# A change to a kernel

A Trainium2 kernel in raw Bass for eight cores. Each change is traced through the code before it is run; then its result is given, and at the end why.

## The inputs

From the reference program:

~~~python
D_MODEL = 1024
BATCH = 8
SEQ = 2048
DEPTH = 2
MIX_WIDTH = D_MODEL
POOL_WIDTH = D_MODEL // 4
POOL_WINDOWS = (2, 4, 8, 16)
POOL_GROUPS = len(POOL_WINDOWS)
POOL_GROUP_DIM = POOL_WIDTH // POOL_GROUPS
RET_WIDTH = (MIX_WIDTH - POOL_WIDTH) // 2
RET_HEADS = 4
RET_DV = RET_WIDTH // RET_HEADS
RET_DK = RET_DV // 2
RET_CHUNK = 128
ROPE_BASE = 10000.0
GLA_WIDTH = MIX_WIDTH - POOL_WIDTH - RET_WIDTH
GLA_HEADS = 4
GLA_DV = GLA_WIDTH // GLA_HEADS
GLA_DK = GLA_DV // 2
GLA_CHUNK = 64
GLA_GATE_RANK = 16
GLA_GATE_TAU = 16.0
D_FF = 2816
CONV_WIDTH = 3
EPS = 1e-6
IN_SPLITS = (POOL_WIDTH,
             RET_HEADS * RET_DK, RET_HEADS * RET_DK, RET_WIDTH, RET_WIDTH,
             GLA_HEADS * GLA_DK, GLA_HEADS * GLA_DK, GLA_WIDTH, GLA_GATE_RANK, GLA_WIDTH)
D_IN = (POOL_WIDTH + 2 * RET_HEADS * RET_DK + 2 * RET_WIDTH
        + 2 * GLA_HEADS * GLA_DK + 2 * GLA_WIDTH + GLA_GATE_RANK)
def setup_inputs(seed: int = 0) -> dict:
    key = jax.random.key(seed)
    ks = jax.random.split(key, 20)
    L, D, F = DEPTH, D_MODEL, D_FF
    nrm = jax.random.normal
    x = nrm(ks[0], (BATCH, SEQ, D), jnp.float32)
    c = nrm(ks[1], (BATCH, D), jnp.float32)
    offsets = jax.random.randint(ks[2], (BATCH, 1), 0, 4096, dtype=jnp.int32)
    positions = (jnp.arange(SEQ, dtype=jnp.int32)[None, :] + offsets).astype(jnp.int32)
    ada_w = nrm(ks[3], (L, D, 6 * D), jnp.float32) * 0.02
    ada_b = nrm(ks[4], (L, 6 * D), jnp.float32) * 0.02
    norm1_g = 1.0 + 0.1 * nrm(ks[5], (L, D), jnp.float32)
    w_in = nrm(ks[6], (L, D, D_IN), jnp.float32) * D ** -0.5
    pool_w = nrm(ks[7], (L, POOL_GROUPS, POOL_GROUP_DIM, POOL_GROUP_DIM), jnp.float32) * POOL_GROUP_DIM ** -0.5
    pool_scale = 1.0 + 0.1 * nrm(ks[8], (L, POOL_WIDTH), jnp.float32)
    gla_wa2 = nrm(ks[9], (L, GLA_GATE_RANK, GLA_HEADS * GLA_DK), jnp.float32) * GLA_GATE_RANK ** -0.5
    gla_ba = 0.1 * nrm(ks[10], (L, GLA_HEADS * GLA_DK), jnp.float32)
    gla_norm_g = 1.0 + 0.1 * nrm(ks[11], (L, GLA_WIDTH), jnp.float32)
    w_out = nrm(ks[12], (L, MIX_WIDTH, D), jnp.float32) * MIX_WIDTH ** -0.5
    norm2_g = 1.0 + 0.1 * nrm(ks[13], (L, D), jnp.float32)
    w_up = nrm(ks[14], (L, D, 2 * F), jnp.float32) * D ** -0.5
    conv_w = nrm(ks[15], (L, CONV_WIDTH, 2 * F), jnp.float32) * CONV_WIDTH ** -0.5
    conv_b = 0.02 * nrm(ks[16], (L, 2 * F), jnp.float32)
    w_down = nrm(ks[17], (L, F, D), jnp.float32) * F ** -0.5
    final_g = 1.0 + 0.1 * nrm(ks[18], (D,), jnp.float32)
    return {"x": x, "c": c, "positions": positions, "ada_w": ada_w, "ada_b": ada_b,
            "norm1_g": norm1_g, "w_in": w_in, "pool_w": pool_w, "pool_scale": pool_scale,
            "gla_wa2": gla_wa2, "gla_ba": gla_ba, "gla_norm_g": gla_norm_g, "w_out": w_out,
            "norm2_g": norm2_g, "w_up": w_up, "conv_w": conv_w, "conv_b": conv_b,
            "w_down": w_down, "final_g": final_g}
~~~

## The kernel

This version passes the check below. Parts that the changes do not touch are left out, as marked.

~~~python
import math
import numpy as np
import concourse.bass as bass
import concourse.mybir as mybir
from concourse.bass_utils import run_bass_kernel_spmd
F32 = mybir.dt.float32; BF16 = mybir.dt.bfloat16; I32 = mybir.dt.int32; U8 = mybir.dt.uint8
ALU = mybir.AluOpType; AF = mybir.ActivationFunctionType
AX = mybir.AxisListType
D = 1024; T = 2048; KC = 8; DIN = 2576; DFF = 2816; NJ = 22
EPS = 1e-6
COLS = {}
_o = 0
# ... lines 13 to 49 left out
def host_consts():
# ... lines 51 to 56 left out
    def put(tab, dst, key, arr):
        o, n = tab[key]
        dst[:, o:o + n] = arr
# ... lines 60 to 106 left out
        self.sem = nc.alloc_semaphore(name)
        self.n = 0
    def up(self, ins, by=1):
        ins.then_inc(self.sem, by)
        self.n += by
        return self.n
def build(nc):
# ... lines 114 to 133 left out
    RLIM = 212832
    arena = nc.alloc_sbuf_tensor("arena", [128, RLIM], U8)
# ... lines 136 to 139 left out
    ps = [ps01[:, 0:512], ps01[:, 512:1024], ps23[:, 0:512], ps23[:, 512:1024], ps45[:, 0:512], ps45[:, 512:1024], ps6[:, :], ps7[:, :]]
    PAIR = [ps01, ps23, ps45]
    class Bump:
        def __init__(self, base, limit): self.o = base; self.limit = limit
        def alloc(self, nbytes, dt, pat=None, **kw):
            assert self.o + nbytes <= self.limit, (self.o, nbytes, self.limit)
            a = arena[:, self.o:self.o + nbytes].bitcast(dt)
            self.o += (nbytes + 31) // 32 * 32
            return a.rearrange(pat, **kw) if pat else a
    X = arena[:, 0:65536].bitcast(F32).rearrange("p (b k t) -> p b k t", b=8, k=KC)
    def xrows(m, t0, w_):
        if w_ > 256:
            return X[:, t0 // 256:(t0 + w_) // 256, m, :]
        return X[:, t0 // 256, m, t0 % 256:t0 % 256 + w_]
    CB = Bump(65536, RLIM)
# ... lines 155 to 159 left out
    modT = CB.alloc(2 * 48 * 4, F32, "p (l j) -> p l j", l=2)
    a12 = CB.alloc(2 * 2 * 8 * 4, F32, "p (l s k) -> p l s k", l=2, s=2)
# ... lines 162 to 164 left out
    onesb = CB.alloc(128 * 2, BF16)
# ... lines 166 to 186 left out
    spb = CB.alloc(4 * 64 * 4, F32, "p (h d) -> p h d", h=4)
    gaT = CB.alloc(256 * 2, BF16)
    wa2b = CB.alloc(192 * 2, BF16)
    PWblk = CB.alloc(2 * 128 * 2, BF16, "p (a c) -> p a c", a=2)
    halo = CB.alloc(2 * 44 * 4, F32, "p (i c) -> p i c", i=2)
    halc = CB.alloc(2 * 44 * 4, F32, "p (i c) -> p i c", i=2)
    RA = CB.o
    RBB = RA + 45056
    RC = RBB + 61952
    MA = Bump(RA, RBB)
    Win = MA.alloc(KC * DIN * 2, BF16, "p (k c) -> p k c", k=KC)
# ... lines 198 to 204 stand in the diff
    NY = Bump(yo, RA + KC * DIN * 2)
    xn2 = NY.alloc(KC * 256 * 4, F32, "p (k t) -> p k t", k=KC)
    sq2 = NY.alloc(KC * 256 * 2, BF16, "p (k t) -> p k t", k=KC)
    wdx = [arena[:, RA + 5632 * i:RA + 5632 * (i + 1)].bitcast(BF16).rearrange("p (j c) -> p j c", j=NJ) for i in range(5)]
    assert RA + 5632 * 5 <= yo
    MB = Bump(RBB, RC)
    Wout = MB.alloc(KC * D * 2, BF16, "p (k c) -> p k c", k=KC)
    yT = MB.alloc(2 * KC * 256 * 2, BF16, "p (s k t) -> p s k t", s=2, k=KC)
    F = MB.alloc(2 * 384 * 4, F32, "p (s a c i) -> p s a c i", s=2, a=2, c=8)
    rotA = MB.alloc(384 * 4, F32, "p (c f i) -> p c f i", c=8, f=2)
    rotB = MB.alloc(384 * 4, F32, "p (c f i) -> p c f i", c=8, f=2)
    kT = MB.alloc(4 * 128 * 2, BF16, "p (q t) -> p q t", q=4)
    v = MB.alloc(768 * 2, BF16)
    sg = MB.alloc(2 * 768 * 4, F32, "p (s c) -> p s c", s=2)
    STm = MB.alloc(8 * 128 * 2, BF16, "p (h t) -> p h t", h=8)
    R = MB.alloc(4 * 96 * 4, F32, "p (q v) -> p q v", q=4)
    tmpR = MB.alloc(4 * 96 * 4, F32, "p (q v) -> p q v", q=4)
    Rbf = MB.alloc(2 * 4 * 96 * 2, BF16, "p (s q v) -> p s q v", s=2, q=4)
    G = MB.alloc(2 * 4 * 4, F32, "p (s q) -> p s q", s=2)
    sqO = MB.alloc(768 * 4, F32)
    ss = MB.alloc(8 * 4, F32); lnss = MB.alloc(8 * 4, F32); rs8 = MB.alloc(8 * 4, F32)
# ... lines 226 to 231 stand in the diff
    modlo = [arena[:, RBB + 34816 + 4096 * i:RBB + 36864 + 4096 * i].bitcast(BF16).rearrange("p (k c) -> p k c", k=8) for i in range(4)]
    FBB = Bump(RBB, RC)
    actb = FBB.alloc(NJ * 1024 * 2, BF16, "p (j t) -> p j t", j=NJ)
    wd = [FBB.alloc(NJ * 128 * 2, BF16, "p (j c) -> p j c", j=NJ) for i in range(3)]
    MC = Bump(RC, RLIM)
    hT = MC.alloc(2 * KC * 256 * 2, BF16, "p (s k t) -> p s k t", s=2, k=KC)
# ... lines 238 to 243 stand in the diff
    adar = [RM.alloc(D * 4, F32) for i in range(3)]
    modsum = RM.alloc(48 * 4, F32)
    TB_ = Bump(nb0, nb0 + 8192)
    posf = TB_.alloc(16 * 4, F32)
    ang = TB_.alloc(384 * 4, F32, "p (t i) -> p t i", t=16)
    ang2 = TB_.alloc(384 * 4, F32, "p (t i) -> p t i", t=16)
    kf = TB_.alloc(384 * 4, F32, "p (t i) -> p t i", t=16)
    rrs = TB_.alloc(384 * 4, F32, "p (t i) -> p t i", t=16)
    MODPS = lambda i: ps[7][:, 384 + i:385 + i]
    d_tab = Tally(nc, "d_tab"); d_cols = Tally(nc, "d_cols"); d_cbt = Tally(nc, "d_cbt")
# ... lines 254 to 263 left out
    def sems(text):
        return [Tally(nc, n) for n in text.split()]
    (p_mod, p_st, p_ga, p_sc, p_gl, p_wo, p_cs, p_ds, p_o, p_qkr, p_v, p_u, p_qkg, p_pool, p_tr, p_gr, p_pm, p_gg, p_yt,
     p_n2st, p_up, p_dn, p_ost) = sems(
        "p_mod p_st p_ga p_sc p_gl p_wo p_cs p_ds p_o p_qkr p_v p_u p_qkg p_pool p_tr p_gr p_pm p_gg p_yt "
        "p_n2st p_up p_dn p_ost")
    (a_crow, a_am, a_c, a_hi, a_trig, a_sq, a_ln, a_rstd, a_ga, a_e1, a_spb, a_eb, a_sqo, a_v, a_ls, a_rs, a_u, a_pool, a_sgr, a_pm, a_sgg,
     a_n2sq, a_n2ln, a_n2rs, a_y, a_silu, a_osq, a_oln, a_ors) = sems(
        "a_crow a_am a_c a_hi a_trig a_sq a_ln a_rstd a_ga a_e1 a_spb a_eb a_sqo a_v a_ls a_rs a_u a_pool a_sgr a_pm a_sgg "
        "a_n2sq a_n2ln a_n2rs a_y a_silu a_osq a_oln a_ors")
    (v_cst, v_cp, v_lo, v_trig, v_ch, v_mod, v_der, v_zero, v_gc, v_mk, v_x, v_tmp, v_rb, v_rot, v_ss, v_qkg, v_y1, v_y, v_tr, v_h, v_yt,
# ... lines 275 to 281 stand in the diff
    QN = (0, 32, 32)
    def mods(l, t):
        a = QN[l] + 3 * (t + 1)
        return range(a, min(a + 3, QN[l + 1])) if t >= -1 else range(0)
    def n_wu(J):
        return 16 * (J // 3 + 1)
    def n_wd(r, m):
        return 16 * ((3, 3, 2)[m % 3] * r + m // 3 + 1)
    def in_t(t): return 0 <= t < 16
    def in_c(t): return 0 <= t + 1 < 16
# ... lines 292 to 294 left out
    def n_wo(l, t, b):
        return 32 * l + (2 * (t - 2) + b + 1 if t >= 2 else 0)
    def n_x(l, t, b):
        return 2 * n_wo(l, t, b)
    T6 = ps[6].bitcast(BF16).rearrange("p (q t) -> p q t", q=8)
    Y7 = ps[7][:, 0:384].bitcast(BF16).rearrange("p (i t) -> p i t", i=6)
    O01 = ps01[:, :].rearrange("p (b c) -> p b c", b=2)[:, :, 0:384]
    V23 = ps23[:, :].rearrange("p (b c) -> p b c", b=2)[:, :, 0:384]
    WSC = (0, 1, 5, 6, 7)
    FBW = (256, 256, 256, 256, 256, 256, 256, 128)
# ... lines 305 to 311 stand in the diff
                e.wait_ge(a_am.sem, i - 2)
            d_adar[i % 3].up(e.dma_start(out=adar[i % 3], in_=ada_t[i]), 16)
    def sp_program():
        e = nc.sync
        d_cols.up(e.dma_start(out=cols, in_=cols_d), 16)
        d_tab.up(e.dma_start(out=posi, in_=pos_d), 16)
        d_tab.up(e.dma_start(out=ctab, in_=ctab_d), 16)
        for jc in range(16):
            if jc >= 8:
                e.wait_ge(v_lo.sem, jc - 7)
            d_mod32[jc % 8].up(e.dma_start(out=modring32[jc % 8], in_=ada_w[0, jc]), 16)
        e.wait_ge(d_win.sem, 128)
        for l in range(2):
            if l == 1:
                sp_adar(e)
                e.wait_ge(p_dn.sem, 32); e.wait_ge(v_dn.sem, 32)
            if l == 0:
                e.wait_ge(p_mod.sem, 16)
            for i, k in enumerate(WSC):
                if l == 0 and i in (2, 4):
                    sp_x(e, i // 2 + 1)
                e.wait_ge(g_wo.sem, nn(5 * l + i - 1))
# ... lines 334 to 346 left out
        d_cbt.up(e.dma_start(out=cbt, in_=cbt_d), 16)
# ... lines 348 to 357 left out
        d_win.up(e.dma_start(out=Win[:, k, :], in_=wiv[:, k, :]), 16)
# ... lines 359 to 362 left out
        d_small.up(e.dma_start(out=wa2b[0:16, :], in_=gla_wa2[l]), 16)
        d_small.up(e.dma_start(out=wa2b[32:33, :], in_=gla_ba[l:l + 1, :]), 16)
# ... lines 365 to 369 left out
    def pool_wu(e, J):
        l, j = J // 44, J % 22
        if J % 44 < 3:
            e.wait_ge(p_gg.sem, 16 * (l + 1))
        else:
            e.wait_ge(p_up.sem, 2 * J - 4)
        d_wu[J % 3].up(e.dma_start(out=wu[:, J % 3].rearrange("p k c -> p (k c)"), in_=w_up[l, j]), 16)
    def pool_wd(e, r, m):
        dst, sem = (wd[m % 3], d_wd[m % 3]) if r < 3 or m < 3 else (wdx[m - 3], d_wdx[m - 3])
        sem.up(e.dma_start(out=dst.rearrange("p j c -> p (j c)"), in_=w_down[r // 2, m]), 16)
    def pool_mixer(e, l):
        if l == 0:
            e.wait_ge(p_mod.sem, 16)
        else:
            e.wait_ge(p_dn.sem, 32); e.wait_ge(v_dn.sem, 32)
        for i in range(QN[l], min(QN[l] + 3, QN[l + 1])):
            pool_mod(e, i)
        for k in (2, 3, 4):
            d_wout.up(e.dma_start(out=Wout[:, k, :], in_=w_out[l][k * 128:(k + 1) * 128, :]), 16)
        e.memset(R, 0.0)
        g_zero.up(e.memset(Rbf[:, 0], 0.0))
        if l == 0:
            e.wait_ge(d_tab.sem, 32); e.wait_ge(a_trig.sem, 2)
            pool_iter(e, l, -4)
            pool_iter(e, l, -3)
        for t in range(-2, 18):
            pool_iter(e, l, t)
# ... lines 397 to 409 stand in the diff
        par = (t + 1) % 2
        if 0 <= t + 2 < 16:
            e.wait_ge(v_rb.sem, nn(n))
            g_F.up(e.tensor_tensor(F[:, t % 2], cstab[:, t + 2].unsqueeze(2).broadcast_to([128, 2, 8, 24]),
                                   fac.unsqueeze(1).unsqueeze(3).broadcast_to([128, 2, 8, 24]), ALU.mult))
        if st_duo(t - 1) is not None:
# ... lines 416 to 427 stand in the diff
        if in_c(t):
            e.wait_ge(v_rot.sem, n + 1); e.wait_ge(v_qkg.sem, n + 1); e.wait_ge(p_ds.sem, nn(n))
            for a in range(2):
                ins = e.tensor_copy(kpad[:, 4 * a:4 * a + 4, :].rearrange("p (b h) d -> p b (h d)", h=2).rearrange("p b (x d) -> p b x d", d=64)[:, :, 0:4:3, 0:48],
                                    qkt[:, 8 * a + 4:8 * a + 8, 0:48].rearrange("p (b h) d -> p b h d", h=2))
            g_kp.up(ins)
        if -1 <= t <= 1:
            for i in ((0, 1), (2, 3), (4,))[t + 1]:
                k = WSC[i]
                sc = col(("pscale", l), k, 1) if k < 2 else col(("gng", l), k - 5, 1)
                e.wait_ge(d_wst[i % 2].sem, 16 * ((3, 2)[i % 2] * l + i // 2 + 1))
                g_wo.up(e.tensor_scalar(Wout[:, k, :], wst[i % 2], sc, None, ALU.mult))
    def pool_am(e, i):
        e.wait_ge(d_adar[i % 3].sem, 16 * (i // 3 + 1))
        if i == 0:
            e.wait_ge(a_crow.sem, 1)
        g_am.up(e.tensor_tensor(adar[i % 3], adar[i % 3], crow, ALU.mult))
    def pool_ffn(e, l):
# ... lines 446 to 453 stand in the diff
                if J + 3 < 44 * (l + 1):
                    pool_wu(e, J + 3)
                e.wait_ge(a_silu.sem, J + 1)
# ... lines 457 to 462 stand in the diff
                e.wait_ge(p_up.sem, 88); e.wait_ge(g_act.sem, 44)
            if r == 3:
                e.wait_ge(p_up.sem, 176)
            for m in range(8):
                if m + 3 < 8:
                    if r < 3:
                        e.wait_ge(p_dn.sem, 16 * r + 2 * m + 2)
                    pool_wd(e, r, m + 3)
                if hf == 0 and m < 4:
                    pool_n2(e, l, 4 + m)
# ... lines 473 to 497 left out
    def pe_mixer(e, l):
        if l == 0:
            e.wait_ge(v_cp.sem, 2)
            for jc in range(16):
                e.wait_ge(v_lo.sem, jc + 1)
                pe_mod_split(e, ps[7][:, 2 * jc:2 * jc + 2], modhi[jc % 4], modlo[jc % 4])
            e.wait_ge(v_cst.sem, 1)
            pe_iter(e, l, -4)
            pe_iter(e, l, -3)
        else:
# ... lines 508 to 524 stand in the diff
            ins = e.matmul(ps[bank][:, 0:c1 - c0], hT[:, c // 2 % 2, k, 128 * (c % 2):128 * (c % 2) + 128], Win[:, k, c0:c1],
                           start=(k == 0), stop=(k == KC - 1))
        if done is not None:
            done.up(ins)
    def pe_wo(e, l, t, b):
        m0 = 4 * (t % 2) + 2 * b
        for i in range(2):
            for k in range(KC):
                ins = e.matmul(ps[4 + b][:, 256 * i:256 * i + 256], Wout[:, k, (m0 + i) * 128:(m0 + i + 1) * 128],
                               yT[:, (t - 2) // 2 % 2, k, :], start=(k == 0), stop=(k == KC - 1))
        p_wo.up(ins)
# ... lines 536 to 541 left out
    def pe_iter(e, l, t):
# ... lines 543 to 545 left out
        if in_t(t):
            e.wait_ge(v_tr.sem, g + 1)
            e.wait_ge(v_y1.sem, g)
# ... lines 549 to 557 left out
        if in_w(t):
            du = (t - 2) // 2
            if t == 2:
                e.wait_ge(d_wout.sem, 48 * (l + 1)); e.wait_ge(g_wo.sem, 5 * (l + 1))
            e.wait_ge(v_yt.sem, 16 * l + 2 * du + 2); e.wait_ge(a_pm.sem, 16 * l + 2 * du + 2)
# ... lines 563 to 565 left out
            e.wait_ge(a_pm.sem, 16 * l + min(t, 16))
            if not in_c(t):
                e.wait_ge(v_x.sem, n_x(l, t - 1, 0))
# ... lines 569 to 577 left out
        if in_t(t):
            e.wait_ge(v_yt.sem, nn(g))
            e.wait_ge(a_v.sem, g + 1); e.wait_ge(g_kp.sem, g + 1)
# ... lines 581 to 586 left out
            if t == 0:
                e.wait_ge(g_zero.sem, l + 1)
            else:
                e.wait_ge(g_rbf.sem, g)
# ... lines 591 to 593 left out
                ins = e.matmul(o, qz[:, h // 2, h % 2, :], Rbf[:, t % 2, h // 2, :], start=False, stop=True)
            p_o.up(ins)
        if in_c(t):
            if t == -1:
                e.wait_ge(d_win.sem, 128 * (l + 1)); e.wait_ge(d_cbt.sem, 16)
            e.wait_ge(v_h.sem, 8 * l + c // 2 + 1)
            e.wait_ge(v_x.sem, n_x(l, t - 1, 1))
            if ga_duo(t - 1) is not None:
                e.wait_ge(a_ga.sem, 8 * l + ga_duo(t - 1) + 1)
            e.wait_ge(v_rb.sem, n)
            pe_proj(e, c, 256, 640, 5, p_qkr)
# ... lines 605 to 610 stand in the diff
            pe_proj(e, c, 0, 256, 6, p_u)
            e.wait_ge(v_x.sem, n_x(l, t, 0))
            e.wait_ge(v_qkg.sem, n); e.wait_ge(a_pm.sem, nn(g))
            if st_duo(t - 1) is not None:
                e.wait_ge(a_ln.sem, 8 * l + st_duo(t - 1) + 1)
            pe_proj(e, c, 1408, 1792, 4, p_qkg)
        if in_w(t):
            e.wait_ge(v_rb.sem, 16 * l + min(c, 15) + 1)
            e.wait_ge(v_x.sem, n_x(l, t - 1, 1))
            pe_wo(e, l, t, 1)
        if in_t(t):
            e.wait_ge(v_tmp.sem, g + 1); e.wait_ge(a_u.sem, g + 1)
            for a in range(2):
                for b in range(2):
                    gr = 2 * a + b
                    o = ps[7][:, 128 * a:128 * a + 128]
                    if t == 0:
                        ins = e.matmul(o, upad[:, 0, 128 * gr:128 * gr + 128], Pfirst[:, gr, :], start=(b == 0), stop=(b == 1))
                    else:
# ... lines 630 to 635 stand in the diff
                ins = e.transpose(T6[:, q, :], qkt[:, 2 * q:2 * q + 2, :], ident)
            p_tr.up(ins)
            e.wait_ge(a_v.sem, n + 1)
            pe_proj(e, c, 1024, 1408, 2, p_gr)
        if in_t(t):
            e.wait_ge(v_y.sem, g + 1); e.wait_ge(a_pool.sem, g + 1)
            for i in range(6):
                ins = e.transpose(Y7[:, i, :], ybuf[:, 128 * i:128 * i + 128], ident)
            p_yt.up(ins)
            e.wait_ge(a_pm.sem, g); e.wait_ge(v_x.sem, n_x(l, t, 0))
            for a in range(2):
                ins = e.matmul(ps[4][:, 256 + 128 * a:384 + 128 * a], PWblk[:, a, :], pooledT[:, a, :], start=True, stop=True)
            p_pm.up(ins)
        if in_c(t):
            pe_proj(e, c, 2192, 2576, 3, p_gg)
        if ga_duo(t) is not None:
            if t == -2:
                e.wait_ge(d_win.sem, 128 * (l + 1))
            e.wait_ge(v_h.sem, 8 * l + ga_duo(t) + 1)
            e.wait_ge(v_x.sem, n_x(l, t, 1))
            e.wait_ge(v_rb.sem, nn(n + 1 if in_c(t) else 0))
            for k in range(KC):
                ins = e.matmul(ps[5][:, 0:256], Win[:, k, 2176:2304], hT[:, ga_duo(t) % 2, k, :], start=(k == 0), stop=(k == KC - 1))
            p_ga.up(ins)
        if st_duo(t) is not None:
            e.wait_ge(a_sq.sem, 8 * l + st_duo(t) + 1)
            e.wait_ge(v_qkg.sem, nn(n + 1 if in_c(t) else 0)); e.wait_ge(a_pm.sem, nn(g + 1))
            for k in range(KC):
# ... lines 664 to 670 stand in the diff
            if l == 1 and hf == 1:
                pe_down_last(e)
            else:
                pe_down(e, l, hf)
    def pe_up(e, l, hf, j):
        J = 44 * l + 22 * hf + j
        e.wait_ge(d_wu[J % 3].sem, n_wu(J))
# ... lines 678 to 689 stand in the diff
        for m in range(8):
            e.wait_ge(d_wd[m % 3].sem, n_wd(r, m))
            w = wd[m % 3]
            if m == 0:
                e.wait_ge(v_dn.sem, 16 * r)
                pe_down_two(e, r, w)
            else:
                for tb in range(2):
                    e.wait_ge(v_dn.sem, 16 * r + 2 * m + tb - 1)
                    for j in range(NJ):
                        ins = e.matmul(ps[6 + tb], w[:, j, :], actb[:, j, 512 * tb:512 * tb + 512], start=(j == 0), stop=(j == NJ - 1))
                    p_dn.up(ins)
            if hf == 0 and m < 4:
                if m == 0:
                    e.wait_ge(v_conv.sem, 44 * r + 44)
                pe_n2(e, l, 4 + m)
# ... lines 706 to 709 left out
    def pe_down_two(e, r, w):
        e.wait_ge(g_act.sem, 22 * r + 20)
        for tb in range(2):
            for j in range(20):
                e.matmul(ps[6 + tb], w[:, j, :], actb[:, j, 512 * tb:512 * tb + 512], start=(j == 0), stop=False)
        e.wait_ge(g_act.sem, 22 * r + 21)
        e.matmul(ps[6], w[:, 20, :], actb[:, 20, 0:512], start=False, stop=False)
        e.wait_ge(g_act.sem, 22 * r + 22)
        p_dn.up(e.matmul(ps[6], w[:, 21, :], actb[:, 21, 0:512], start=False, stop=True))
        for j in (20, 21):
            ins = e.matmul(ps[7], w[:, j, :], actb[:, j, 512:1024], start=False, stop=(j == 21))
        p_dn.up(ins)
# ... lines 722 to 727 left out
    def pe_down_last(e):
        e.wait_ge(v_dn.sem, 48)
        for i in range(32):
# ... lines 731 to 733 left out
            elif i < 8:
# ... lines 735 to 741 left out
            if i == 0:
                e.wait_ge(g_act.sem, 86)
            if i < 2:
                for j in range(20):
                    e.matmul(b[:, 0:w_], w[:, j, :], actb[:, j, c0:c0 + w_], start=(j == 0), stop=False)
                if i == 1:
                    for m2 in range(2):
                        for j in (20, 21):
                            e.wait_ge(g_act.sem, 67 + j)
                            ins = e.matmul(ps[LASTB[m2]], wd[m2][:, j, :], actb[:, j, 0:512], start=False, stop=(j == 21))
                        p_dn.up(ins)
# ... lines 753 to 755 left out
            p_dn.up(ins)
# ... lines 757 to 761 left out
    def pe_final(e, i):
        e.wait_ge(a_osq.sem, i + 1); e.wait_ge(a_oln.sem, i)
        for k in range(KC):
            ins = e.matmul(ps[3][:, 0:FBW[i]], onesb, sq2[:, k, 0:FBW[i]], start=(k == 0), stop=(k == KC - 1))
        p_ost.up(ins)
    def pe_last_stat(e, k0, k1):
        for k in range(k0, k1):
            e.wait_ge(a_osq.sem, 8 + k + 1)
            ins = e.matmul(ps[2][:, 0:128], onesb, sq2[:, k, 0:128], start=(k == 0), stop=(k == KC - 1))
        if k1 == KC:
            p_ost.up(ins)
    def act_program():
# ... lines 774 to 777 left out
        for jc in range(16):
            if jc == 2:
                for i in range(2):
                    d_xin[i].up(e.dma_start(out=X[:, i].rearrange("p k t -> p (k t)"), in_=xT[i]), 16)
# ... lines 782 to 788 left out
                e.wait_ge(v_trig.sem, 2)
                a_trig.up(e.activation(cstab[:, :, 0, :], rrs, AF.Sin))
        for l in range(2):
            act_mixer(e, l)
            act_ffn(e, l)
    def act_mixer(e, l):
        if l == 0:
            e.wait_ge(v_cst.sem, 1); e.wait_ge(a_trig.sem, 2)
            act_iter(e, l, -4)
            act_iter(e, l, -3)
# ... lines 799 to 821 stand in the diff
        a_n2ln.up(e.activation(lnv, ps[3][:, 0:256], AF.Ln, bias=epsc, scale=1.0))
        e.wait_ge(a_n2ln.sem, n + 1)
        a_n2rs.up(e.activation(rstd, lnv, AF.Exp, scale=-0.5))
    def act_iter(e, l, t):
        g = 16 * l + t
        c = t + 1
        n = 16 * l + c
        if st_duo(t - 1) is not None:
# ... lines 830 to 835 stand in the diff
                e.wait_ge(v_zero.sem, 1)
            a_e1.up(e.activation(spb[:, :, 0:48], ps[6][:, 0:192].rearrange("p (h d) -> p h d", h=4), AF.Exp, scale=-1.0))
            e.wait_ge(a_e1.sem, n + 1)
            a_spb.up(e.activation(spb[:, :, 0:48], spb[:, :, 0:48], AF.Ln, bias=onec, scale=1.0))
        if st_duo(t - 1) is not None:
            du = 8 * l + st_duo(t - 1)
            e.wait_ge(a_ln.sem, du + 1); e.wait_ge(g_n1.sem, du)
            a_rstd.up(e.activation(rstd, lnv, AF.Exp, scale=-0.5))
        if in_c(t):
            e.wait_ge(p_cs.sem, n + 1); e.wait_ge(v_qkg.sem, n); e.wait_ge(g_R.sem, nn(n - 1))
# ... lines 846 to 848 left out
        if in_t(t):
            e.wait_ge(p_o.sem, g + 1); e.wait_ge(v_y.sem, g)
            a_sqo.up(e.activation(sqO.rearrange("p (b c) -> p b c", b=2), O01, AF.Square))
# ... lines 852 to 854 left out
        if in_t(t):
            e.wait_ge(v_ss.sem, g + 1); e.wait_ge(a_rs.sem, g)
            a_ls.up(e.activation(lnss, ss, AF.Ln, bias=epsc, scale=1.0 / 96.0))
            e.wait_ge(a_ls.sem, g + 1); e.wait_ge(v_y1.sem, g)
            a_rs.up(e.activation(rs8, lnss, AF.Exp, scale=-0.5))
        if in_c(t):
            e.wait_ge(p_u.sem, n + 1); e.wait_ge(p_pool.sem, nn(g))
            a_u.up(e.copy(upad[:, c % 3].rearrange("p (a x i) -> p a x i", a=2, x=4)[:, :, 0:4:3, :],
                          ps[6][:, 0:256].rearrange("p (a x i) -> p a x i", a=2, x=2)))
        if st_duo(t) is not None:
            du = st_duo(t)
            e.wait_ge(v_h.sem, 8 * l + du)
# ... lines 867 to 875 stand in the diff
            a_sgr.up(e.activation(sg[:, c % 2, 0:384], ps[2][:, 0:384], AF.Silu))
        if in_t(t):
            e.wait_ge(p_pm.sem, g + 1)
            if t == 2:
                e.wait_ge(g_wo.sem, 5 * l + 4)
            if t >= 4:
                e.wait_ge(p_wo.sem, n_wo(l, 2 * (t // 2) - 1, 1))
            a_pm.up(e.copy(yT[:, t // 2 % 2, 0:2, 128 * (t % 2):128 * (t % 2) + 128], ps[4][:, 256:512].rearrange("p (a t) -> p a t", a=2)))
        if in_c(t):
            e.wait_ge(p_gg.sem, n + 1)
            a_sgg.up(e.activation(sg[:, c % 2, 384:768], ps[3][:, 0:384], AF.Silu))
            e.activation(junk, onec, AF.Exp)
        if ga_duo(t) is not None:
            e.wait_ge(p_ga.sem, 8 * l + ga_duo(t) + 1); e.wait_ge(p_gl.sem, nn(n + 1 if in_c(t) else 0))
            a_ga.up(e.copy(gaT[0:16, :], ps[5][0:16, 0:256]))
    def act_ffn(e, l):
        e.wait_ge(p_wo.sem, 32 * (l + 1)); e.wait_ge(v_x.sem, 64 * (l + 1)); e.wait_ge(g_rbf.sem, 16 * (l + 1))
        if l == 0:
            e.wait_ge(d_crow.sem, 16)
# ... lines 895 to 901 stand in the diff
                    act_silu(e, 22 * r + j - 1)
                act_evac(e, l, hf, j, 1)
                if l == 0 and j > 1:
                    act_am(e, 26 * hf + j - 2)
            act_silu(e, 22 * r + 21)
            if l == 0:
                act_am(e, 26 * hf + 20)
                act_am(e, 26 * hf + 21)
            e.wait_ge(g_act.sem, 22 * r + 22)
            if hf == 0:
                e.wait_ge(v_dn.sem, 16 * r)
                for du in range(4, 8):
                    act_n2sq(e, l, du)
                    act_n2rs(e, l, du)
# ... lines 916 to 918 left out
            elif l == 0:
# ... lines 920 to 926 left out
    def act_evac(e, l, hf, j, q):
        J = 44 * l + 22 * hf + j
        u = 2 * J + q; ch = 22 * q + j
        e.wait_ge(p_up.sem, u + 1)
        e.wait_ge(g_act.sem, nn(J - 1))
        if hf == 0:
            e.copy(halo[:, :, ch], PAIR[u % 3][:, 1022:1024])
        a_y.up(e.activation(Y[:, j % 2, q, :], PAIR[u % 3][:, :], AF.Identity, bias=col(("cb", l), ch, 1), scale=col(("cw", l), 88 + ch, 1)))
    def act_am(e, i):
        e.wait_ge(g_am.sem, i + 1)
# ... lines 937 to 940 left out
    def act_final(e, i):
# ... lines 942 to 944 left out
        a_osq.up(e.activation(sq2[:, :, 0:w_], X[:, i, :, 0:w_], AF.Square))
# ... lines 946 to 948 left out
        a_ors.up(e.activation(rstd[:, 0:w_], lnv[:, 0:w_], AF.Exp, scale=-0.5))
    def act_last(e):
        for m in range(KC):
            e.wait_ge(v_dn.sem, 72 + m + 1)
            a_osq.up(e.activation(sq2[:, m, 0:128], xrows(m, 1920, 128), AF.Square))
# ... lines 954 to 956 left out
        a_ors.up(e.activation(rstd[:, 0:128], lnv[:, 0:128], AF.Exp, scale=-0.5))
        e.wait_ge(v_ob.sem, 10)
        d_outb.up(e.dma_start(out=outT[7, :, 1536:2048], in_=ob[:, 0, 512:1024]), 16)
        e.wait_ge(d_outb.sem, 16)
    def pool_last(e):
        GF = col("gf")
        e.wait_ge(d_out[0].sem, 16 * 4)
        for m in range(KC):
            e.wait_ge(v_dn.sem, 72 + m + 1)
            g_last.up(e.tensor_scalar(ob[:, 0, 128 * m:128 * m + 128], xrows(m, 1920, 128), GF[:, m:m + 1], None, ALU.mult))
    def dve_last(e):
        e.wait_ge(a_ors.sem, 9); e.wait_ge(g_last.sem, KC)
        for h in range(2):
            o = ob[:, 0, 512 * h:512 * h + 512].rearrange("p (k t) -> p k t", k=4)
            v_ob.up(e.tensor_tensor(o, o, rstd[:, 0:128].unsqueeze(1).broadcast_to([128, 4, 128]), ALU.mult))
    def dve_program():
# ... lines 973 to 976 left out
        v_cst.up(e.memset(onesb, 1.0 / 1024.0))
# ... lines 978 to 1002 left out
    def dve_trig(e):
# ... lines 1004 to 1007 left out
        chain(e, e.tensor_tensor(ang, posf.unsqueeze(2).broadcast_to([128, 16, 24]), invf.unsqueeze(1).broadcast_to([128, 16, 24]), ALU.mult))
        for n, shift in enumerate((0.0, math.pi / 2)):
            chain(e, e.tensor_scalar(ang2, ang, shift, None, ALU.add))
            chain(e, e.tensor_scalar(kf, ang2, 1.0 / (2.0 * math.pi), MAGIC, ALU.mult, ALU.add))
            chain(e, e.tensor_scalar(kf, kf, MAGIC, None, ALU.subtract))
            e.wait_ge(a_trig.sem, n)
            chain(e, e.scalar_tensor_tensor(rrs, kf, -C1, ang2, ALU.mult, ALU.add))
            chain(e, e.scalar_tensor_tensor(rrs, kf, -C2, rrs, ALU.mult, ALU.add))
            v_trig.up(e.tensor_scalar(rrs, rrs, math.pi, -math.pi, ALU.min, ALU.max))
    def mod_finish(e, l, j0, j1, src):
        o, n = COLS[("adab", l)]
        v_mod.up(e.tensor_tensor(modT[:, l, j0:j1], src, cols[:, o + j0:o + j1], ALU.add))
        e.wait_ge(v_mod.sem, v_mod.n)
    def mod_derive(e, l, which):
        sc = modT[:, l, 8:16] if which == 0 else modT[:, l, 32:40]
        g = col(("g1", l)) if which == 0 else col(("g2", l))
        v_der.up(e.scalar_tensor_tensor(a12[:, l, which, :], sc, 1.0, g, ALU.add, ALU.mult))
        e.wait_ge(v_der.sem, v_der.n)
    def dve_mixer(e, l):
        if l == 0:
            e.wait_ge(p_mod.sem, 16)
            mod_finish(e, 0, 0, 16, ps[7][:, 0:32:2])
            v_mod.up(e.tensor_tensor(modT[:, 0, 0:16], ps[7][:, 1:32:2], modT[:, 0, 0:16], ALU.add))
            e.wait_ge(v_mod.sem, v_mod.n)
            mod_derive(e, 0, 0)
            dve_iter(e, l, -4)
            dve_iter(e, l, -3)
        else:
            e.wait_ge(p_dn.sem, 32)
        for s in range(2):
# ... lines 1038 to 1050 stand in the diff
        e.wait_ge(g_n2.sem, n + 1)
        if du < 4:
            e.wait_ge(p_gg.sem, 16 * (l + 1))
# ... lines 1054 to 1060 stand in the diff
        tk = (t - 2) // 2 * 256
        e.wait_ge(p_wo.sem, n_wo(l, t, b))
        for i in range(2):
            xs = xrows(m0 + i, tk, 256)
            v_x.up(e.scalar_tensor_tensor(xs, ps[4 + b][:, 256 * i:256 * i + 256], modT[:, l, 16 + m0 + i:17 + m0 + i], xs, ALU.mult, ALU.add))
    def dve_iter(e, l, t):
        g = 16 * l + t
        c = t + 1
        n = 16 * l + c
        if in_t(t):
            e.wait_ge(p_sc.sem, g + 1)
            v_mk.up(e.tensor_tensor(STm, ps01[:, :].rearrange("p (h t) -> p h t", h=8), causal.unsqueeze(1).broadcast_to([128, 8, 128]), ALU.mult))
        if in_w(t):
            dve_wo(e, l, t, 0)
        if t == -3 or (t >= 0 and ga_duo(t) is not None):
            du = 0 if t == -3 else ga_duo(t)
            e.wait_ge(g_n1.sem, 8 * l + du + 1); e.wait_ge(p_gg.sem, nn(16 * l + 2 * du - 2)); e.wait_ge(p_ga.sem, nn(8 * l + du - 1))
            for k in range(KC):
                ins = e.tensor_scalar(hT[:, du % 2, k, :], xn[:, k, :], a12[:, l, 0, k:k + 1], modT[:, l, k:k + 1], ALU.mult, ALU.add)
            v_h.up(ins)
        if in_t(t):
# ... lines 1082 to 1088 stand in the diff
        if in_c(t):
            pq = ps[5][:, 0:384].rearrange("p (c f i) -> p c f i", c=8, f=2)
            e.wait_ge(p_qkr.sem, n + 1); e.wait_ge(g_F.sem, n + 1); e.wait_ge(v_rot.sem, n)
            e.tensor_tensor(rotA, pq, F[:, c % 2, 0].unsqueeze(2).broadcast_to([128, 8, 2, 24]), ALU.mult)
            v_rb.up(e.tensor_tensor(rotB, pq, F[:, c % 2, 1].unsqueeze(2).broadcast_to([128, 8, 2, 24]), ALU.mult))
            e.wait_ge(v_rb.sem, n + 1); e.wait_ge(p_tr.sem, n); e.wait_ge(g_kp.sem, n)
            e.tensor_tensor(qkt[:, 0:8, 0:24], rotA[:, :, 0, :], rotB[:, :, 1, :], ALU.subtract)
            v_rot.up(e.tensor_tensor(qkt[:, 0:8, 24:48], rotA[:, :, 1, :], rotB[:, :, 0, :], ALU.add))
        if in_t(t):
            e.wait_ge(a_sqo.sem, g + 1)
            v_ss.up(e.tensor_reduce(ss, sqO.rearrange("p (h v) -> p h v", h=8), AX.X, ALU.add))
        if in_t(t):
            e.wait_ge(a_rs.sem, g + 1)
            v_y1.up(e.tensor_tensor(sqO.rearrange("p (b h v) -> p b h v", b=2, h=4), O01.rearrange("p b (h v) -> p b h v", h=4),
                                    rs8.rearrange("p (b h) -> p b h", b=2).unsqueeze(3).broadcast_to([128, 2, 4, 96]), ALU.mult))
        if in_c(t):
            e.wait_ge(p_qkg.sem, n + 1); e.wait_ge(a_eb.sem, n + 1)
            v_qkg.up(e.tensor_tensor(qkt[:, 8:16, 0:48], ps[4][:, 0:384].rearrange("p (c d) -> p c d", c=8), ebn.rearrange("p (c d) -> p c d", c=8), ALU.mult))
        if in_t(t):
            e.wait_ge(v_y1.sem, g + 1); e.wait_ge(a_sgr.sem, g + 1); e.wait_ge(a_sgg.sem, g + 1); e.wait_ge(p_yt.sem, g)
            v_y.up(e.tensor_tensor(ybuf, sqO, sg[:, t % 2], ALU.mult))
# ... lines 1110 to 1118 left out
        if in_t(t):
            e.wait_ge(p_yt.sem, g + 1)
            if t == 2:
                e.wait_ge(g_wo.sem, 5 * l + 4)
# ... lines 1123 to 1125 left out
    def dve_ffn(e, l):
        for hf in range(2):
            r = 2 * l + hf
            for j in range(NJ):
                dve_conv(e, l, hf, j, 0)
                dve_conv(e, l, hf, j, 1)
# ... lines 1132 to 1139 left out
            for m in range(8):
                for tb in range(2):
                    dve_down(e, l, 16 * r + 2 * m + tb, m, 6 + tb, 1024 * hf + 512 * tb, 512)
                if hf == 0 and m == 0:
                    dve_halo(e, l)
                if hf == 0 and 1 <= m < 5:
                    dve_n2(e, l, 3 + m)
                if r == 1 and m == 6:
                    e.wait_ge(a_am.sem, 48)
                    mod_finish(e, 1, 0, 48, modsum)
                    mod_derive(e, 1, 0)
                    dve_iter(e, 1, -4)
                    dve_iter(e, 1, -3)
    def dve_conv(e, l, hf, j, q):
        J = 44 * l + 22 * hf + j
# ... lines 1155 to 1157 left out
        chain(e, e.scalar_tensor_tensor(Yb[:, 1:1024], P[:, 0:1023], col(("cw", l), 44 + ch, 1), Yb[:, 1:1024], ALU.mult, ALU.add))
        if hf == 1:
            e.tensor_tensor(Yb[:, 0:2], Yb[:, 0:2], halc[:, :, ch], ALU.add)
        v_conv.up(e.scalar_tensor_tensor(Yb[:, 2:1024], P[:, 0:1022], col(("cw", l), ch, 1), Yb[:, 2:1024], ALU.mult, ALU.add))
    def dve_halo(e, l):
        c0 = col(("cw", l), 0, 44); c1 = col(("cw", l), 44, 44)
        v_hal.up(e.tensor_tensor(halc[:, 1, :], halo[:, 1, :], c0, ALU.mult))
        v_hal.up(e.tensor_tensor(halc[:, 0, :], halo[:, 0, :], c0, ALU.mult))
        v_hal.up(e.tensor_tensor(halo[:, 1, :], halo[:, 1, :], c1, ALU.mult))
        e.wait_ge(v_hal.sem, 4 * l + 3)
        v_hal.up(e.tensor_tensor(halc[:, 0, :], halc[:, 0, :], halo[:, 1, :], ALU.add))
        e.wait_ge(v_hal.sem, 4 * l + 4)
    def dve_down(e, l, y, m, b, t0, w_):
        xs = xrows(m, t0, w_)
        po = ps[b][:, 0:w_].rearrange("p (b t) -> p b t", b=w_ // 256) if w_ > 256 else ps[b][:, 0:w_]
        e.wait_ge(p_dn.sem, y + 1)
        v_dn.up(e.scalar_tensor_tensor(xs, po, modT[:, l, 40 + m:41 + m], xs, ALU.mult, ALU.add))
    def dve_final(e, i):
# ... lines 1176 to 1179 left out
        for k in range(KC):
            ins = e.scalar_tensor_tensor(ob[:, i % 2, FBW[i] * k:FBW[i] * (k + 1)], X[:, i, k, 0:FBW[i]], GF[:, k:k + 1], rstd[:, 0:FBW[i]], ALU.mult, ALU.mult)
# ... lines 1182 to 1196 left out
~~~

## The check

Each version is built for the chip and then run in the instruction-level simulator with its race detector on. The run must end, and the outputs must be finite and agree with the reference within bounds. A version can fail by a data race, a semaphore race, a deadlock, NaN or inf, wrong values, a read of memory that it has not written, or a refusal by the build. The simulator fills memory that was never written with NaN and refuses most reads of bytes that still belong to an earlier tile.

## Change 1, to the kernel above

~~~diff
--- before.py
+++ after.py
@@ -198,7 +198,7 @@
     rstd = MA.alloc(256 * 4, F32); lnv = MA.alloc(256 * 4, F32)
     ebn = MA.alloc(384 * 4, F32)
     FA = Bump(RA, RBB)
-    h2 = FA.alloc(KC * 1024 * 2, BF16, "p (k t) -> p k t", k=KC)
+    h2 = [FA.alloc(KC * 512 * 2, BF16, "p (k t) -> p k t", k=KC) for i in range(2)]
     wu = FA.alloc(3 * KC * 256 * 2, BF16, "p (s k c) -> p s k c", s=3, k=KC)
     yo = FA.o
     Y = FA.alloc(2 * 2 * 1024 * 4, F32, "p (s q c) -> p s q c", s=2, q=2)
@@ -226,6 +226,7 @@
     ybuf = MB.alloc(768 * 2, BF16)
     pooledT = MB.alloc(256 * 2, BF16, "p (a t) -> p a t", a=2)
     wst = [MB.alloc(4096, F32), yT[:, 1].rearrange("p k t -> p (k t)").bitcast(F32)]
+    h2t = arena[:, MB.o - 4096:MB.o + 4096].bitcast(BF16).rearrange("p (k t) -> p k t", k=KC)
     modring = [MB.alloc(2048, BF16, "p (k c) -> p k c", k=8) for i in range(3)]
     modring32 = [arena[:, RBB + 4096 * i:RBB + 4096 * (i + 1)].bitcast(F32) for i in range(8)]
     modhi = [arena[:, RBB + 32768 + 4096 * i:RBB + 34816 + 4096 * i].bitcast(BF16).rearrange("p (k c) -> p k c", k=8) for i in range(4)]
@@ -238,6 +239,11 @@
     nb0 = MC.o
     xn = MC.alloc(KC * 256 * 4, F32, "p (k t) -> p k t", k=KC)
     sq = arena[:, nb0:nb0 + KC * 256 * 2].bitcast(BF16).rearrange("p (k t) -> p k t", k=KC)
+    nsq = [sq, hT[:, 0], hT[:, 0], sq2]
+    nxn = [xn, xn, xn, xn2]
+    def h2_of(du):
+        half = h2t if du < 2 else h2[du // 2 % 2]
+        return half[:, :, du % 2 * 256:du % 2 * 256 + 256]
     ob = arena[:, RC:RC + 2 * KC * 256 * 4].bitcast(F32).rearrange("p (s c) -> p s c", s=2)
     RM = Bump(RC, RLIM)
     crow = RM.alloc(D * 4, F32)
@@ -275,7 +281,7 @@
      v_n2, v_hal, v_conv, v_dn, v_ob) = sems(
         "v_cst v_cp v_lo v_trig v_ch v_mod v_der v_zero v_gc v_mk v_x v_tmp v_rb v_rot v_ss v_qkg v_y1 v_y v_tr v_h v_yt "
         "v_n2 v_hal v_conv v_dn v_ob")
-    g_am, g_zero, g_F, g_n1, g_R, g_rbf, g_kp, g_wo, g_n2, g_act, g_last = sems("g_am g_zero g_F g_n1 g_R g_rbf g_kp g_wo g_n2 g_act g_last")
+    g_h2, g_am, g_zero, g_F, g_n1, g_R, g_rbf, g_kp, g_wo, g_n2, g_act, g_last = sems("g_h2 g_am g_zero g_F g_n1 g_R g_rbf g_kp g_wo g_n2 g_act g_last")
     def nn(value):
         return max(value, 0)
     MODQ = [(0, 16 + i) for i in range(32)]
@@ -305,7 +311,8 @@
     def sp_x(e, i):
         d_xin[i].up(e.dma_start(out=X[:, i].rearrange("p k t -> p (k t)"), in_=xT[i]), 16)
     def sp_adar(e):
-        e.wait_ge(p_gg.sem, 16); e.wait_ge(v_h.sem, 8); e.wait_ge(p_st.sem, 8); e.wait_ge(p_ga.sem, 8)
+        e.wait_ge(p_gg.sem, 16); e.wait_ge(p_ga.sem, 8)
+        e.wait_ge(p_n2st.sem, 3); e.wait_ge(g_h2.sem, 2); e.wait_ge(v_n2.sem, 1)
         d_crow.up(e.dma_start(out=crow, in_=crow_d.broadcast_to([128, D])), 16)
         for i in range(48):
             if i >= 3:
@@ -397,13 +404,20 @@
             if t == 14:
                 for j in range(3):
                     pool_wu(e, 44 * l + j)
-            if t == 15:
-                for du in range(4):
-                    pool_n2(e, l, du)
     def pool_n2(e, l, du):
         n = 8 * l + du
-        e.wait_ge(a_n2rs.sem, n + 1); e.wait_ge(v_n2.sem, n)
-        g_n2.up(e.tensor_tensor(xn2, X[:, du], rstd.unsqueeze(1).broadcast_to([128, KC, 256]), ALU.mult))
+        e.wait_ge(a_n2rs.sem, n + 1)
+        if du < 3:
+            e.wait_ge(g_h2.sem, 2 * l + du)
+        elif du >= 4:
+            e.wait_ge(v_n2.sem, 6 * l + du - 2)
+        dst = nxn[du] if du < 4 else xn2
+        g_n2.up(e.tensor_tensor(dst, X[:, du], rstd.unsqueeze(1).broadcast_to([128, KC, 256]), ALU.mult))
+    def pool_h2(e, l, du):
+        e.wait_ge(g_n2.sem, 8 * l + du + 1); e.wait_ge(v_der.sem, 2 * l + 2)
+        for k in range(KC):
+            ins = e.tensor_scalar(h2_of(du)[:, k, :], nxn[du][:, k, :], a12[:, l, 1, k:k + 1], modT[:, l, 24 + k:25 + k], ALU.mult, ALU.add)
+        g_h2.up(ins)
     def pool_iter(e, l, t):
         g = 16 * l + t
         n = g + 1
@@ -416,12 +430,18 @@
             du = 8 * l + st_duo(t - 1)
             e.wait_ge(a_rstd.sem, du + 1)
             g_n1.up(e.tensor_tensor(xn, X[:, du % 8], rstd.unsqueeze(1).broadcast_to([128, KC, 256]), ALU.mult))
+        if 13 <= t < 16:
+            pool_n2(e, l, t - 13)
         if in_t(t):
             e.wait_ge(v_tmp.sem, g + 1); e.wait_ge(a_eb.sem, g + 1)
             e.wait_ge(g_rbf.sem, g); e.wait_ge(g_zero.sem, l + 1)
             g_R.up(e.tensor_tensor(R, tmpR, G[:, t % 2].unsqueeze(2).broadcast_to([128, 4, 96]), ALU.mult))
             e.wait_ge(g_R.sem, g + 1); e.wait_ge(p_o.sem, g)
             g_rbf.up(e.tensor_copy(Rbf[:, (t + 1) % 2], R))
+        if t in (13, 14):
+            pool_h2(e, l, t - 13)
+        if t == 15:
+            pool_n2(e, l, 3)
         for i in mods(l, t):
             if i + 3 < QN[l + 1]:
                 pool_mod(e, i + 3)
@@ -446,8 +466,8 @@
         e.wait_ge(p_wo.sem, 32 * (l + 1)); e.wait_ge(v_x.sem, 64 * (l + 1)); e.wait_ge(a_pm.sem, 16 * (l + 1)); e.wait_ge(g_rbf.sem, 16 * (l + 1))
         for hf in range(2):
             r = 2 * l + hf
-            for m in range(3):
-                e.wait_ge(p_dn.sem, 16 * r)
+            e.wait_ge(p_dn.sem, 16 * r)
+            for m in range(1 if hf == 0 else 3):
                 pool_wd(e, r, m)
             for j in range(NJ):
                 J = 22 * r + j
@@ -457,6 +477,10 @@
                 g_act.up(e.tensor_tensor(actb[:, j, :], Y[:, j % 2, 0, :], Y[:, j % 2, 1, :], ALU.mult))
                 if l == 0:
                     pool_am(e, 26 * hf + j)
+            if hf == 0:
+                e.wait_ge(p_up.sem, 88 * l + 44)
+                for m in range(1, 3):
+                    pool_wd(e, r, m)
             if r == 1:
                 e.wait_ge(p_gl.sem, 16); e.wait_ge(p_pm.sem, 16)
                 pool_small(e, 1)
@@ -508,17 +532,15 @@
             e.wait_ge(v_dn.sem, 32)
         for t in range(-2, 18):
             pe_iter(e, l, t)
-            if t == 15:
-                pe_n2(e, l, 0)
-            if t == 16:
-                pe_n2(e, l, 1)
-        pe_n2(e, l, 2)
-        pe_n2(e, l, 3)
+            if 12 <= t < 15:
+                e.wait_ge(a_sgg.sem, 16 * l + t + 2)
+                pe_n2(e, l, t - 12)
     def pe_n2(e, l, du):
         n = 8 * l + du
         e.wait_ge(a_n2sq.sem, n + 1); e.wait_ge(a_n2ln.sem, n)
+        src = nsq[du] if du < 4 else sq2
         for k in range(KC):
-            ins = e.matmul(ps[3][:, 0:256], onesb, sq2[:, k, :], start=(k == 0), stop=(k == KC - 1))
+            ins = e.matmul(ps[3][:, 0:256], onesb, src[:, k, :], start=(k == 0), stop=(k == KC - 1))
         p_n2st.up(ins)
     def pe_proj(e, c, c0, c1, bank, done=None):
         for k in range(KC):
@@ -605,6 +627,8 @@
             if not in_w(t):
                 pe_cs(e, n)
             e.wait_ge(a_sgr.sem, n); e.wait_ge(a_sgg.sem, n)
+            if 13 <= t:
+                e.wait_ge(a_n2ln.sem, 8 * l + t - 12)
             pe_proj(e, c, 640, 1024, 2)
             pe_proj(e, c, 1792, 2176, 3, p_v)
             e.wait_ge(a_eb.sem, n + 1)
@@ -630,6 +654,8 @@
                         e.matmul(o, upad[:, t % 3, 128 * gr:128 * gr + 128], Pcur[:, gr, :], start=(b == 0), stop=False)
                         ins = e.matmul(o, upad[:, (t - 1) % 3, 128 * gr:128 * gr + 128], Pprev[:, gr, :], start=False, stop=(b == 1))
             p_pool.up(ins)
+            if t == 15:
+                pe_n2(e, l, 3)
         if in_c(t):
             e.wait_ge(a_u.sem, n + 1); e.wait_ge(v_rot.sem, n + 1); e.wait_ge(v_qkg.sem, n + 1)
             for q in range(8):
@@ -664,7 +690,6 @@
                 ins = e.matmul(ps[4][:, 0:256], onesb, sq[:, k, :], start=(k == 0), stop=(k == KC - 1))
             p_st.up(ins)
     def pe_ffn(e, l):
-        e.wait_ge(v_x.sem, 64 * (l + 1)); e.wait_ge(a_pm.sem, 16 * (l + 1))
         for hf in range(2):
             for j in range(NJ):
                 pe_up(e, l, hf, j)
@@ -678,12 +703,23 @@
         for q in range(2):
             u = 2 * J + q
             e.wait_ge(v_conv.sem, nn(u - 2))
+            first = hf == 0 and u < 88 * l + 3
+            if first and u % 3 == 0:
+                e.wait_ge(v_y1.sem, 16 * (l + 1))
+            if first and u % 3 == 1:
+                e.wait_ge(a_n2ln.sem, 8 * l + 4); e.wait_ge(a_sgr.sem, 16 * (l + 1))
+            if first and u % 3 == 2:
+                e.wait_ge(v_x.sem, 64 * (l + 1)); e.wait_ge(a_pm.sem, 16 * (l + 1))
             for tb in range(2):
                 if j == 0 and q == 0:
-                    e.wait_ge(v_n2.sem, 8 * l + 4 * hf + 2 * tb + 2)
+                    if hf == 0 and tb == 0:
+                        e.wait_ge(g_h2.sem, 2 * l + 2)
+                    else:
+                        e.wait_ge(v_n2.sem, 6 * l + 4 * hf + 2 * tb)
+                src = h2t if hf == 0 and tb == 0 else h2[tb]
                 for k in range(KC):
                     ins = e.matmul(PAIR[u % 3][:, 512 * tb:512 * tb + 512], wu[:, J % 3, k, 128 * q:128 * q + 128],
-                                   h2[:, k, 512 * tb:512 * tb + 512], start=(k == 0), stop=(k == KC - 1))
+                                   src[:, k, :], start=(k == 0), stop=(k == KC - 1))
             p_up.up(ins)
     def pe_down(e, l, hf):
         r = 2 * l + hf
@@ -799,23 +835,17 @@
         else:
             e.wait_ge(p_dn.sem, 32); e.wait_ge(v_dn.sem, 32)
         for t in range(-2, 18):
-            if t == 15:
-                e.wait_ge(p_gg.sem, 16 * (l + 1)); e.wait_ge(g_n1.sem, 8 * (l + 1))
-                act_n2sq(e, l, 0)
             act_iter(e, l, t)
-            if t == 15:
-                act_n2rs(e, l, 0)
-                act_n2sq(e, l, 1)
-            if t == 16:
-                act_n2rs(e, l, 1)
-                act_n2sq(e, l, 2)
-        act_n2rs(e, l, 2)
-        act_n2sq(e, l, 3)
-        act_n2rs(e, l, 3)
     def act_n2sq(e, l, du):
         n = 8 * l + du
         e.wait_ge(p_n2st.sem, n)
-        a_n2sq.up(e.activation(sq2, X[:, du], AF.Square))
+        if du == 0:
+            e.wait_ge(v_h.sem, 8 * (l + 1))
+        elif du < 3:
+            e.wait_ge(p_gg.sem, 16 * l + 14); e.wait_ge(p_ga.sem, 8 * (l + 1))
+        elif du == 3:
+            e.wait_ge(p_gg.sem, 16 * (l + 1))
+        a_n2sq.up(e.activation(nsq[du] if du < 4 else sq2, X[:, du], AF.Square))
     def act_n2rs(e, l, du):
         n = 8 * l + du
         e.wait_ge(p_n2st.sem, n + 1); e.wait_ge(g_n2.sem, n)
@@ -830,6 +860,10 @@
             du = 8 * l + st_duo(t - 1)
             e.wait_ge(p_st.sem, du + 1); e.wait_ge(a_rstd.sem, du)
             a_ln.up(e.activation(lnv, ps[4][:, 0:256], AF.Ln, bias=epsc, scale=1.0))
+        if 13 <= t < 16:
+            act_n2rs(e, l, t - 13)
+        if t == 15:
+            act_n2sq(e, l, 3)
         if in_c(t):
             e.wait_ge(p_gl.sem, n + 1)
             if t == -1:
@@ -867,9 +901,13 @@
             if l == 0:
                 e.wait_ge(d_xin[du].sem, 16)
             a_sq.up(e.activation(sq, X[:, du], AF.Square))
+        if 12 <= t < 15:
+            act_n2sq(e, l, t - 12)
         if in_t(t):
             e.wait_ge(p_pool.sem, g + 1); e.wait_ge(p_pm.sem, g)
             a_pool.up(e.copy(pooledT, ps[7][:, 0:256].rearrange("p (a t) -> p a t", a=2)))
+        if t == 15:
+            act_n2rs(e, l, 3)
         if in_c(t):
             e.activation(kcol[:, 5:6], onec, AF.Silu)
             e.wait_ge(p_gr.sem, n + 1); e.wait_ge(v_y.sem, nn(n - 1))
@@ -895,7 +933,7 @@
             a_crow.up(e.activation(crow, crow, AF.Silu))
         for hf in range(2):
             r = 2 * l + hf
-            e.wait_ge(v_n2.sem, 8 * l + 4 * hf + 4)
+            e.wait_ge(v_n2.sem, 6 * l + 4 * hf + 2)
             for j in range(NJ):
                 act_evac(e, l, hf, j, 0)
                 if j > 0:
@@ -1038,13 +1076,12 @@
             v_gc.up(e.tensor_copy(G[:, s, 0:2], gamc))
         for t in range(-2, 18):
             dve_iter(e, l, t)
+            if t == 12:
+                mod_derive(e, l, 1)
             if t == 15:
-                mod_derive(e, l, 1)
-                dve_n2(e, l, 0)
+                dve_n2(e, l, 2)
             if t == 16:
-                dve_n2(e, l, 1)
-        dve_n2(e, l, 2)
-        dve_n2(e, l, 3)
+                dve_n2(e, l, 3)
     def dve_n2(e, l, du):
         n = 8 * l + du
         S2 = modT[:, l, 24:32]; A2 = a12[:, l, 1, :]
@@ -1054,7 +1091,7 @@
         else:
             e.wait_ge(p_up.sem, 88 * l + 44)
         for k in range(KC):
-            ins = e.tensor_scalar(h2[:, k, du % 4 * 256:du % 4 * 256 + 256], xn2[:, k, :], A2[:, k:k + 1], S2[:, k:k + 1], ALU.mult, ALU.add)
+            ins = e.tensor_scalar(h2_of(du)[:, k, :], (nxn[du] if du < 4 else xn2)[:, k, :], A2[:, k:k + 1], S2[:, k:k + 1], ALU.mult, ALU.add)
         v_n2.up(ins)
     def dve_wo(e, l, t, b):
         m0 = 4 * (t % 2) + 2 * b
@@ -1082,7 +1119,7 @@
             e.wait_ge(p_ds.sem, g + 1); e.wait_ge(g_R.sem, g); e.wait_ge(g_zero.sem, l + 1)
             if t == 1 and l == 0:
                 mod_finish(e, l, 16, 24, ps[7][:, 384:392])
-            if t == 15:
+            if t == 12:
                 if l == 0:
                     mod_finish(e, l, 24, 48, ps[7][:, 392:416])
             v_tmp.up(e.tensor_tensor(tmpR, ps[7][:, 0:384].rearrange("p (q v) -> p q v", q=4), R, ALU.add))
~~~

### Trace

1. The diff, in order.
 - `h2` becomes two 8192-byte halves. `h2t` is a view over `wst[0]` and the bytes after it.
 - `nsq`, `nxn` and `h2_of` choose the buffers per duo. `g_h2` is a new semaphore.
 - `sp_adar` waits on p_n2st, g_h2 and v_n2 in place of v_h and p_st.
 - Pool: n2 of duos 0-3 moves to t=13..15, and `pool_h2` is new. `wd[1]` and `wd[2]` load late in the first half.
 - PE: n2 statistics move to t=12..15 in ps[3]. The entry wait of `pe_ffn` is split by PSUM pair.
 - ACT: the squares move to t=12..15.
 - DVE: `mod_derive` and the last `mod_finish` move to t=12. v_n2 now counts 6 per layer.

2. Bytes of `h2t`, relative to RBB.
 - Wout ends at 16384, yT 24576, F 27648, rotA 29184, rotB 30720, kT 31744, v 33280, sg 39424, STm 41472, R 43008, tmpR 44544, Rbf 46080, G 46112, sqO 49184.
 - The three 32-byte vectors end at 49280, ybuf 50816, pooledT 51328, wst[0] 55424. `modring` ends at 61568, below 61952.
 - `h2t` is therefore 51328..59520: `wst[0]`, `modring[0]` and `modring[1]`, exactly. Its 8192 bytes equal 8·512·2.
 - `actb` ends at 45056. `wd[0]` is 45056..50688, `wd[1]` 50688..56320, `wd[2]` 56320..61952. Only `wd[1]` and `wd[2]` overlap `h2t`.

3. Are older bytes of `h2t` still in use at t=13?
 - `wst[0]` is read by Pool itself up to t=1.
 - `mods(0,t)` starts at 3(t+1), so slots 30 and 31 fall at t=9. For layer 1 the range is empty.
 - The PE lines that read `modring` are left out. The existing `mod_finish(16,24)` at t=1 needs slots 0..7, and slots 6 and 7 fall at t=1. This agrees with PE using slot i in the iteration `mods` gives, so t=12 follows the last one.
 - `pool_h2` waits `v_der` at `2 * l + 2`. DVE raises that after its p_ds wait at t=12, and PE matmuls complete in program order. This closes.
 - v_der counts: layer 0 gives 1 then 2; layer 1 gives 3 in `dve_ffn`, then 4. The threshold matches.

4. Are later writers of `h2t` held?
 - `wd[1]` and `wd[2]` in the first half come after `e.wait_ge(p_up.sem, 88 * l + 44)`, when every first-half read is done.
 - In the second half PE reads only `h2[0]` and `h2[1]`.
 - The layer-1 `wst` DMA waits p_dn 32. Each `d_wd` semaphore still sees its loads in the old order. These close.

5. Squares and `xn`.
 - Duo 0 writes `sq`, the first half of `xn`, after `v_h` reaches 8(l+1). DVE raises it at t=12, since `ga_duo` starts at t=-2 and duo 7 falls at t=12. This also covers the reads of rstd by `g_n1`.
 - PE reads `sq`; ACT passes p_n2st before a_n2rs; Pool then writes `xn`. The read is over by then.
 - Duos 1 and 2 write `hT[:, 0]`. Its last chunks are 12 and 13, and p_gg at 16l+14 covers chunk 13. p_ga at 8(l+1) covers the gate reads. Duo 2 also waits p_n2st 8l+2, which covers PE's read of duo 1.
 - Duo 3 writes `sq2`, inside Win, after p_gg 16(l+1).

6. `xn` reuse: duo 1 waits g_h2 2l+1 and duo 2 waits 2l+2, so each earlier normalised duo has been consumed. Duo 3 goes to `xn2`, after a_n2rs of duo 3 and therefore after p_gg. Duo 4 waits v_n2 6l+2, both DVE duos. `rstd` is rewritten only after g_n2 of the preceding duo.

7. X contents: wo at t=2d+2 and 2d+3 finishes duo d, so duo 3 is final at t=9. ACT reads from t=12 behind v_h, which DVE increments after those updates on a strict FIFO queue. Closed.

8. ps[3].
 - At the end of t=12 PE waits a_sgg 16l+14, which is chunk 13's read, then writes n2 of duo 0.
 - At t=13 `e.wait_ge(a_n2ln.sem, 8 * l + t - 12)` is 8l+1, before bank 3 is written again. At t=14 it is 8l+2.
 - At the end of t=14 a_sgg is 16l+16. At t=15 duo 3 waits a_n2ln 8l+3. No read of the bank is left open.

9. Is there a cycle?
 - PE end of 12 needs ACT's square at 12, which needs v_h at 12, which PE's own gate matmuls at 12 already needed.
 - ACT start of 13 needs that PE statistic. Pool at 13 needs a_n2rs from there, and delivers g_R and g_rbf for iteration 14.
 - ACT start of 14 needs g_n2 8l+1 from Pool at 13, and PE end of 13.
 - At t=15 ACT does n2rs(2), then square 3. PE passes p_pool and does n2 of duo 3. ACT's n2rs(3) needs g_n2 8l+3, which Pool issues before `g_R` from a_n2rs 8l+3. Pool then waits for a_n2rs 8l+4 after `g_rbf`.
 - PE's p_yt follows n2 of duo 3 and asks nothing later of Pool. `dve_n2(3)` after iteration 16 needs only that Pool step. Every edge points back, so none closes a loop.

10. v_n2 and h2.
 - DVE handles duos 2..7, six per layer.
 - First half: tb 0 waits g_h2 2l+2, tb 1 waits v_n2 6l+2. Second half: 6l+4 means duos 2-5, then 6l+6.
 - `h2_of` sends duos 2, 3 to `h2[1]`, 4, 5 to `h2[0]` and 6, 7 to `h2[1]`, which is what `pe_up` reads.
 - `h2[1]` lies over Win, but `dve_n2` waits p_gg 16(l+1). Duos 4 and up wait p_up 88l+44.
 - ACT's 6l+2 before writing Y covers the reads of `xn2`; the statistic from `sq2` is finished before that.

11. The split PE waits.
 - Layer 0 has u=0,1,2 with residues 0,1,2. Layer 1 has u=88,89,90 with residues 1,2,0. All pairs are visited.
 - ps01's last reader is v_y1, which follows a_sqo through v_ss and a_rs. ps23 has a_n2ln of duo 3 and a_sgr; a_sgg was taken at the end of t=14. ps45 has v_x and a_pm.
 - ps6 and ps7 come later, behind `g_act`, which follows Pool's own v_x and a_pm waits.

12. `sp_adar`: `crow` overlays `hT[:, 0]`, last read for p_n2st 3. `adar[0]` overlays `hT[:, 1]`, covered by p_gg and p_ga. `adar[1]` and `adar[2]` overlay `xn`, read by `pool_h2` (g_h2 2) and by `dve_n2(2)` (v_n2 1). The dropped v_h and p_st are implied through those. Nothing is lost.

13. Legality of `pool_h2`: all operands are in SBUF, with fp32 [P,1] scalars and a bf16 output. The Trainium skill's GPSIMD page warns that successive Pool instructions do not order the cores against each other. Here each core stays on its own partitions, and a g_n2 wait stands in front anyway.

14. `mod_finish(24,48)` at t=12 reads ps[7] after p_ds and before `v_tmp`, and PE waits v_tmp before writing its pool product there. It has the same protection as the call at t=1.

15. Weighing: no fault stands. The riskiest new access is the write of `h2t` over `modring` and under `wd[1]` and `wd[2]`. It is closed on one side by the v_der wait and on the other by p_up 88l+44. What remains uncertain is the PE mod lines that are left out. The forecast is a pass.

Verdict before the run: it passes the check (chance of passing: 88 in 100).

### Result

The version passed the check. It also gave the right result on a Trainium2 chip.

## Why change 1 passed

A near version failed with a data race:

~~~text
RaceCondition: Single-core race (core 0)
WRITE(arena) without proper synchronization with prior op READ(arena) which is Pool instruction #156, but this WRITE is only synchronized with Pool instructions through #154.
Prior Instruction I-576 :  PL TensorScalarPtr out=[dt.bfloat16@arena_set+92560:[[106416, 128], [1, 256]]] in=[dt.float32@arena_set+50856:[[53208, 128], [1, 256]], dt.float32@arena_set+17000:[[53208, 128], [1, 1]], dt.float32@arena_set+16920:[[53208, 128], [1, 1]]] op0=AluOpType.mult reverse0=False op1=AluOpType.add reverse1=False apply_transpose=False is_tensor_scalar_addr=False is_scalar_tensor_tensor=False is_tensor_tensor_scan=False negate_second_output=False 
[cut]
~~~

From that version to this one:

~~~diff
--- before.py
+++ after.py
@@ -408,5 +408,5 @@
         n = 8 * l + du
         e.wait_ge(a_n2rs.sem, n + 1)
-        if du < 2:
+        if du < 3:
             e.wait_ge(g_h2.sem, 2 * l + du)
         elif du >= 4:
@@ -704,9 +704,10 @@
             u = 2 * J + q
             e.wait_ge(v_conv.sem, nn(u - 2))
-            if hf == 0 and u == 88 * l:
+            first = hf == 0 and u < 88 * l + 3
+            if first and u % 3 == 0:
                 e.wait_ge(v_y1.sem, 16 * (l + 1))
-            if hf == 0 and u == 88 * l + 1:
+            if first and u % 3 == 1:
                 e.wait_ge(a_n2ln.sem, 8 * l + 4); e.wait_ge(a_sgr.sem, 16 * (l + 1))
-            if hf == 0 and u == 88 * l + 2:
+            if first and u % 3 == 2:
                 e.wait_ge(v_x.sem, 64 * (l + 1)); e.wait_ge(a_pm.sem, 16 * (l + 1))
             for tb in range(2):
~~~

The tightest spot is `xn`. `nxn = [xn, xn, xn, xn2]` makes duos 0, 1 and 2 share it, so `pool_n2` for duo 2 overwrites bytes that `pool_h2` for duo 1 reads. `if du < 3:` makes duo 2 wait for `g_h2` at `2 * l + 2`, which only duo 1's `pool_h2` raises.

The near version had `if du < 2:`, so duo 2 had no such wait. Its message shows the read. The two scalar operands lie (17000 - 16920) * 4 = 320 bytes apart, as `a12[:, l, 1, k]` and `modT[:, l, 24 + k]` do for l = 0. Input minus output is 203424 - 185120 = 18304 bytes, which equals 70144 - 51328 - 512. That is `pool_h2` of duo 1, reading `xn` and writing `h2t`. The message does not name the write, but in the printed code the next write of those bytes is `pool_n2` of duo 2. The numbers fit it. Allocations are rounded to 32 bytes, so 16920 * 4 = 67680 forces k = 0, the first instruction of that `pool_h2`. At t=14 it follows `g_R` and `g_rbf`, and Pool itself waits for `g_R`, two instructions before the read, as #154 is before #156.

The rule, from the message, is that queue position on Pool does not count as synchronisation. On a chip the near version was not run; both operations start at the same partition, so harm there is unproved.

The other hunk moves layer 1's first waits onto the right pair: u = 88 uses `PAIR[1]`, where the near version had, of these waits, only the one on `v_y1`, which is for `PAIR[0]`. The message does not reach that.

The trace in hindsight. The forecast was right. Step 6 decided it: "duo 2 waits 2l+2" is the wait whose loss made the near version race. Step 11 covers the other altered lines: residues 1, 2, 0 for u = 88, 89, 90 are right. Step 15 ranked `h2t` as riskiest, while the near run broke at `xn`. Step 3 rested partly on left-out PE `modring` lines, and step 5 on the left-out `ga_duo`, inferred from `if t == -2`. The pass settles those doubts for the simulator; the chip run gave the right result.

To carry over. When a change makes several successive duos share one scratch buffer, check that every rewrite, the last one included, waits for the previous reader's semaphore, directly or through a chain of waits, or follows an explicit drain, even on the same Pool queue. Check also that waits on rotating PSUM pairs follow the pair index in every layer.
